# A change to a kernel

A Trainium2 kernel in raw Bass. Each change is traced through the code before it is run; then its result is given, and at the end why.

## The inputs

From the reference program:

~~~python
D_MODEL = 2048
BATCH = 1
SEQ = 512
DEPTH = 1
DEC_BATCH = 8
DEC_SEQ = 4
PAST_LEN = 4096
PAGE_SIZE = 128
N_META = 16
H_A = 4
DH_A = 128
D_A = H_A * DH_A
H_IDX = 16
D_IDX = 64
TOPK_MAX = 256
N_BUCKETS = 32
MAX_DIST = 128
Q_BLOCK = 128
H_B = 12
P_B = 64
D_B = H_B * P_B
N_B = 128
G_B = 2
CONV_W = 4
CONV_B = D_B + 2 * G_B * N_B
H_C = 6
DK_C = 128
DV_C = 128
D_C = H_C * DV_C
CONV_C = 2 * H_C * DK_C + H_C * DV_C
D_MIX = D_A + D_B + D_C
D_FF = 4 * D_MODEL
CHUNK = 64
EPS = 1e-6
ATTN_SCALE = DH_A ** -0.5
IDX_SCALE = (H_IDX * D_IDX) ** -0.5
SPLIT_SIZES = (D_A, D_A, D_A, H_IDX * D_IDX, D_IDX, H_IDX, D_B, CONV_B, H_B, CONV_C, D_C, H_C, H_C)
N_IN = sum(SPLIT_SIZES)
kernel_name = "hybrid_dsa_ssd_gdn_decode_step"
~~~

The reference program's inputs, by name, type and shape:

~~~text
x_prompt: float32 [1, 512, 2048]
x_sample: float32 [8, 4, 2048]
cache_k: float32 [1, 320, 128, 4, 128]
cache_v: float32 [1, 320, 128, 4, 128]
cache_kidx: float32 [1, 320, 128, 64]
page_table: int32 [8, 32]
state_ssm_conv: float32 [1, 8, 3, 1280]
state_ssm: float32 [1, 8, 12, 64, 128]
state_gdn_conv: float32 [1, 8, 3, 2304]
state_gdn: float32 [1, 8, 6, 128, 128]
meta_tokens: float32 [16, 2048]
rel_bias: float32 [32, 4]
norm_mix: float32 [1, 2048]
w_in: float32 [1, 2048, 7784]
q_norm: float32 [1, 128]
k_norm: float32 [1, 128]
ssm_conv_w: float32 [1, 4, 1280]
ssm_conv_b: float32 [1, 1280]
ssm_dt_bias: float32 [1, 12]
ssm_A_log: float32 [1, 12]
ssm_D: float32 [1, 12]
ssm_norm: float32 [1, 768]
gdn_conv_w: float32 [1, 4, 2304]
gdn_dt_bias: float32 [1, 6]
gdn_A_log: float32 [1, 6]
gdn_norm: float32 [1, 128]
w_out: float32 [1, 2048, 2048]
norm_mlp: float32 [1, 2048]
w_up: float32 [1, 2048, 8192]
w_down: float32 [1, 8192, 2048]
~~~

## The kernel

This version passes the check below. Parts that the changes do not touch are left out, as marked.

~~~python
from collections import namedtuple
from contextlib import ExitStack
import numpy as np
import concourse.bass as bass
from concourse import mybir
F32 = mybir.dt.float32
U32 = mybir.dt.uint32
I32 = mybir.dt.int32
ALU = mybir.AluOpType
ACT = mybir.ActivationFunctionType
AX = mybir.AxisListType
AP = bass.AP
P = 128
# ... lines 14 to 16 left out
TP = SEQ + META
DB, DT = 8, 4
TS = DB * DT
TOK = TP + TS
HALF = TOK // 2
# ... lines 22 to 33 left out
NCONV = (CB + CC) // P
# ... lines 35 to 43 left out
R_QI, R_CONV = 0, 1024
# ... lines 45 to 123 left out
class LoadAndNorm:
    def __init__(self, nc, dram, sb):
        self.nc, self.dram, self.sb = nc, dram, sb
    def enter(self, ctx, stage, ps):
        sem = lambda n: ctx.enter_context(self.nc.semaphore(f"ln_{n}"))
        sbuf = lambda n, s: ctx.enter_context(self.nc.sbuf_tensor(f"ln_{n}", s, F32))
        self.xT, self.first3, self.tile = sbuf("xT", [P, KT, TOK]), sbuf("x_tok", [P, 3, D]), sbuf("tile", [P, 4, TOK])
        self.ss, self.rstd = sbuf("ss", [P, 5]), sbuf("rstd", [P, TOK])
        self.stage, self.turn_ps, self.rstd_ps = stage, ps[4:8], ps[2:4]
        self.x_in = [sem(f"x_in{i}") for i in range(5)]
        (self.turned, self.evac, self.saved, self.squared, self.root, self.inv, self.spread, self.rstd_ready, self.gained,
         self.h_hi, self.lo_even, self.lo_odd) = (sem(n) for n in (
             "turned", "evac", "saved", "squared", "root", "inv", "spread", "rstd_ready", "gained", "h_hi",
             "lo_even", "lo_odd"))
# ... lines 138 to 147 left out
    def sync(self, sp):
        for i in range(5):
            for row, n, name, src in tile_rows(i):
                a = self.dram[name] if name == "meta_tokens" else self.dram[name].rearrange("a b d -> (a b) d")
                sp.dma_start(self.x_tok(i)[row:row + n, :], a[src:src + n, :]).then_inc(self.x_in[i], 16)
# ... lines 153 to 156 left out
        ident = self.sb["ident"]
# ... lines 158 to 179 left out
        h, sb = self.sb["h"], self.sb
# ... lines 181 to 187 left out
        for rows, cols in ((slice(0, P), slice(0, 4)), (slice(0, TAIL), slice(4, 5))):
# ... lines 189 to 205 left out
        for rows, cols in ((slice(0, P), slice(0, 4)), (slice(0, TAIL), slice(4, 5))):
# ... lines 207 to 227 left out
    def tile_low(self, pool, k):
        h = self.sb["h"]
# ... lines 230 to 236 stand in the diff
    with ExitStack() as ctx:
        sem = lambda n: ctx.enter_context(nc.semaphore(f"{tag}_{n}"))
        stage = ctx.enter_context(nc.sbuf_tensor(f"{tag}_stage", [P, 4, CH], F32))
        ps = [ctx.enter_context(nc.psum_tensor(f"{tag}_ps{n}", [P, CH], F32)) for n in range(banks)]
        raw_in, hi_ready, split = ([sem(f"{n}{q}") for q in range(PARTS)] for n in ("raw_in", "hi_ready", "split"))
        product, stepped, evac = sem("product"), sem("stepped"), sem("evac")
        stored = [sem(f"stored{n}") for n in range(4)]
        if front:
            front.enter(ctx, stage, ps)
# ... lines 246 to 253 stand in the diff
            return token_ps[b % len(token_ps)] if side and b < feature_out else ps[(b - feature_out) % banks]
        def bank_free(pe, b):
            if side and b < feature_out:
                if b >= len(token_ps):
                    pe.wait_ge(evac, b - len(token_ps) + 1)
            elif b - feature_out >= banks:
                pe.wait_ge(evac, b - banks + 1)
            elif feature_out:
                pe.wait_ge(evac, feature_out)
# ... lines 263 to 284 left out
        def _(sp):
            if front:
                front.sync(sp)
            for n, ld in enumerate(loads):
                half = ld.kn // PARTS
                for q in range(PARTS):
                    if n:
                        sp.wait_ge(split[q], n)
                    at = 0
                    for col, width in ld.segs:
                        k0 = ld.k0 + half * q
                        src = dram["w_in"][0, P * k0:P * (k0 + half), col:col + width]
                        dst = raw[:, q, whole(q, n)].rearrange("p (k w) -> p k w", k=half)[:, :, at:at + width]
                        sp.dma_start(dst, src.rearrange("(k p) w -> p k w", p=P)).then_inc(raw_in[q], 16)
                        at += width
                if front and n == 1:
# ... lines 301 to 306 stand in the diff
        def _(pe):
            if front:
                front.tensor(pe)
            for n, ld in enumerate(loads):
# ... lines 311 to 317 left out
                if ld.kind == "F":
                    for k in range(KT):
                        wait_for_split(k)
                        for a, x in ((0, 0), (0, 1), (1, 0)):
                            for y in range(2):
                                first, last = k == 0 and a == x == 0, k == KT - 1 and a == 1
                                if first:
                                    bank_free(pe, b + y)
                                ins = pe.matmul(bank_of(b + y)[:, 0:HALF], piece(a, k), f32r(h[:, x, k, two_halves(y)]),
# ... lines 327 to 352 left out
        def _(act):
# ... lines 354 to 362 left out
            if front:
                front.roots_out(act)
                for k in range(KT):
                    front.tile_high(act, k)
                    if k % 4 == 0 and k:
                        high(k // 4)
            else:
# ... lines 370 to 376 stand in the diff
                    else:
                        rows, cols = slice(0 if x < 4 else 64, P), ld.width
# ... lines 379 to 397 stand in the diff
                front.turn_out(dve)
                for k in range(KT):
                    front.tile_parts(dve, k)
            spent, work = 0, side.vector(dve) if side else iter(())
# ... lines 402 to 411 stand in the diff
            low(pool, 0)
            if front:
                for k in range(0, KT, 2):
                    front.tile_low(pool, k)
# ... lines 416 to 424 left out
class Chain:
    def __init__(self, eng, sem):
        self.eng, self.sem, self.n = eng, sem, 0
    def __call__(self, ins):
        self.n += 1
        ins.then_inc(self.sem, 1)
        self.eng.wait_ge(self.sem, self.n)
# ... lines 432 to 442 stand in the diff
        sbuf = lambda n, s: ctx.enter_context(nc.sbuf_tensor(n, s, F32))
        R = 4
        xp = sbuf("conv_x", [P, R, XW])
# ... lines 446 to 465 stand in the diff
        rate = sbuf("g_rate", [P, 18])
        by_block = sbuf("g_by_block", [P, 9, 18])
        squares, rn = sbuf("g_squares", [P, 2 * HC, P]), sb["rn"]
        ps = ctx.enter_context(nc.psum_tensor("g_ps", [P, 5, 36], F32))
        pe_ps = ctx.enter_context(nc.psum_tensor("g_el", [P, 13, 18], F32))
        g_par_in, cleared, raw_in, g_chain, exp_u, ln_w, exp_b, rate_ready, g_ready, sums, cums, done = (
            sem(f"g_{n}") for n in ("par_in", "cleared", "raw_in", "chain", "exp_u", "ln_w", "exp_b", "rate_ready",
# ... lines 473 to 477 left out
        def _(sp):
            sp.dma_start(par[:, :, :], dram["conv_par"]).then_inc(par_in, 16)
            sp.dma_start(state[:, :, :, :], dram["conv_state"]).then_inc(par_in, 16)
            def gate_inputs():
                for dst, name, at, n in ((bias, "ssm_dt_bias", 0, 12), (bias, "gdn_dt_bias", 12, 6),
                                         (alog, "ssm_A_log", 0, 12), (alog, "gdn_A_log", 12, 6),
                                         (sb["ssm_d"], "ssm_D", 0, 12)):
                    sp.dma_start(dst[:, at:at + n], dram[name][0].partition_broadcast(P)).then_inc(g_par_in, 16)
                sp.dma_start(sb["upto"][:, :], consts["c_upto"]).then_inc(g_par_in, 16)
                sp.dma_start(sb["same"][:, :], consts["c_same"]).then_inc(g_par_in, 16)
                sp.dma_start(sb["members"][:, :], consts["c_members"]).then_inc(g_par_in, 16)
                sp.wait_ge(cleared, 1)
                for i in range(5):
                    rows = slice(P * i, P * i + NT[i])
# ... lines 492 to 504 stand in the diff
                sp.dma_start(dram[prompt][0, 0], last3_t[0:3, at:at + n]).then_inc(saved, 16)
                sp.dma_start(dram[sample][0].rearrange("b j f -> (b j) f"), last3_t[3:27, at:at + n]).then_inc(saved, 16)
            sp.wait_ge(saved, 64)
        @block.gpsimd
        def _(pool):
            pool.memset(raw[:, :, :], 0.0).then_inc(cleared, 1)
            for n in range(R):
                last = pool.memset(xp[:, n, 0:3], 0.0)
# ... lines 513 to 537 stand in the diff
            def tokens_out(f):
                n, turn = nth[strips[f]], before(f)
                act.wait_ge(turned, turn + 1)
# ... lines 541 to 543 left out
            def gate_steps(f):
# ... lines 545 to 559 left out
                if 0 <= i < 5:
                    n = NT[i]
                    act.wait_ge(small_out, before(AT_SQUARES - 2))
                    if i:
                        act.wait_ge(summed, i)
                    act.activation(squares[0:n, :, :], sb["tm"][0:n, i, T_GQ:T_GV].rearrange("p (h e) -> p h e", h=12),
# ... lines 566 to 578 stand in the diff
                gate_steps(f)
            act.wait_ge(summed, 5)
            act.activation(rn[:, :, :], rn[:, :, :], ACT.Sqrt, bias=sb["eps"][:, 0:1]).then_inc(root, 1)
        @block.vector
        def _(dve):
# ... lines 584 to 590 stand in the diff
                if f == AT_GATES:
                    step(dve.memset(rn[:, :, :], 1.0))
# ... lines 593 to 606 left out
                if f == AT_GATES + 4:
# ... lines 608 to 617 left out
                    for b in range(9):
                        ins = dve.tensor_scalar(by_block[0:TAIL, b, :], g[0:TAIL, 4, :], sb["members"][0:TAIL, b:b + 1], None,
# ... lines 620 to 632 left out
                if 0 <= i < 5:
                    n = NT[i]
                    dve.wait_ge(sq_ready, i + 1)
# ... lines 636 to 652 stand in the diff
            gate_step(dve.tensor_scalar(rn[:, :, 0:6], rn[:, :, 0:6], float(DK) ** -0.5, None, ALU.mult))
        @block.tensor
        def _(pe):
            ident = sb["ident"]
            def turn(f):
# ... lines 658 to 664 stand in the diff
            def gate_sums():
                pe.wait_ge(g_ready, 1)
# ... lines 667 to 671 left out
                    if i < 4:
                        pe.matmul(pe_ps[:, i, :], sb["ones"][:, :], g[:, i, :], start=True, stop=True)
# ... lines 674 to 684 stand in the diff
                    gate_sums()
def bc(ap, shape):
    return ap.broadcast_to(shape)
# ... lines 688 to 700 left out
def scans(nc, dram, consts, sb):
    with ExitStack() as ctx:
        sem = lambda n: ctx.enter_context(nc.semaphore(f"sc_{n}"))
        sbuf = lambda n, s: ctx.enter_context(nc.sbuf_tensor(f"sc_{n}", s, F32))
# ... lines 705 to 1112 left out
        sem = lambda n: ctx.enter_context(nc.semaphore(f"tl_{n}"))
        sbuf = lambda n, s: ctx.enter_context(nc.sbuf_tensor(f"tl_{n}", s, F32))
# ... lines 1115 to 1136 left out
        zeroed = sem("zeroed")
# ... lines 1138 to 1140 left out
        loaded, saved = sem("loaded"), sb["states_saved"]
# ... lines 1142 to 1507 left out
        sem = lambda n: ctx.enter_context(nc.semaphore(f"gn_{n}"))
# ... lines 1509 to 1588 left out
    while any(at is not None for at in due):
# ... lines 1590 to 1603 left out
        sem = lambda n: ctx.enter_context(nc.semaphore(f"ao_{n}"))
        sbuf = lambda n, s: ctx.enter_context(nc.sbuf_tensor(f"ao_{n}", s, F32))
# ... lines 1606 to 1628 left out
        x_in, x_out = ([sem(f"{n}{q}") for q in range(4)] for n in ("x_in", "x_out"))
        raw_in, hi_ready, split = ([sem(f"{n}{q}") for q in range(PARTS)] for n in ("raw_in", "hi_ready", "split"))
        f32r = lambda ap: ap.bitcast(F32R)
        rows, keys = [P, P, P, P, TAILP], [P * (i + 1) for i in range(4)] + [TP]
# ... lines 1633 to 1661 left out
        bank = lambda step: s_ps[first_use[step] % 2]
# ... lines 1663 to 2048 left out
NROW = TS * HA
NSEL = TOPS + DT
SEG = PAST // 2
# ... lines 2052 to 2056 left out
TOKEN_LOADS = 24
# ... lines 2058 to 2065 left out
    own = (h[:, None, None] == np.arange(HA)[None, :, None]) & (b[:, None, None] == np.arange(TS)[None, None, :] // DT)
    rows = np.concatenate([(np.arange(P) % 32)[:, None], (PAST + t)[:, None], h[:, None] == np.arange(HA),
                           b[:, None] == np.arange(DB), own.reshape(NROW, NROW)], axis=1)
# ... lines 2069 to 2072 left out
R_MOD, R_QPOS, R_HEAD, R_BATCH, R_OWN = 0, 1, 2, 2 + HA, 2 + HA + DB
T_REP, T_CAUSAL, T_NEWPOS = 0, NROW, NROW + DT
def sample_scores(nc, dram, consts, sb):
    with ExitStack() as ctx:
        sem = lambda n: ctx.enter_context(nc.semaphore(f"ss_{n}"))
        sbuf = lambda n, s, t=F32: ctx.enter_context(nc.sbuf_tensor(f"ss_{n}", s, t))
# ... lines 2079 to 2081 left out
        raw, laid = sbuf("raw", [P, GR, 2, 4 * DI]), sbuf("laid", [P, 2, 4, 2, DI])
# ... lines 2083 to 2125 left out
            step(dve.tensor_scalar(ptf[:, :], ptf[:, :], 32.0, sb["c_rows"][:, R_MOD:R_MOD + 1], ALU.mult, ALU.add))
# ... lines 2127 to 2163 left out
            dve.tensor_tensor(sc[seg, SEG:], c_ps[0][seg, 0:DT], sb["c_toks"][seg, T_CAUSAL:T_CAUSAL + DT], ALU.add
                              ).then_inc(s["sc_out"], 1)
# ... lines 2166 to 2236 left out
    def __init__(self, nc, dram, sb):
        self.nc, self.dram, self.sb = nc, dram, sb
    def enter(self, ctx, attend):
        names = ("in", "sq", "chain", "summed", "root", "normed", "turned", "out", "saved")
        self.s = {n: ctx.enter_context(self.nc.semaphore(f"si_{n}")) for n in names}
        self.chosen = ctx.enter_context(self.nc.semaphore("cf_chain"))
        self.gains, self.ss = attend.gains[0:TS, :, :], attend.ss[0:TS, :]
        self.sq = attend.prod[0:TS, :, :].rearrange("p x (h e) -> p (x h) e", e=DH)
        self.ps = attend.o_ps[:, 0:8 * TS].rearrange("p (x t) -> p x t", x=8)
    def vector(self, dve):
        s, sb, gains, ss, ps = self.s, self.sb, self.gains, self.ss, self.ps
# ... lines 2248 to 2275 left out
    def sync(self, sp, n, stored):
        s, sb, dram = self.s, self.sb, self.dram
        if n == 16:
            sp.wait_ge(stored[0], 32)
            sp.wait_ge(stored[1], 48)
            sp.wait_ge(stored[2], 64)
            sp.dma_start(sb["s_qkv"][:, :], dram["projN"][TP:TOK, 0:3 * DA]).then_inc(s["in"], 16)
            for x, name in enumerate(("q_norm", "k_norm")):
                sp.dma_start(self.gains[:, x, :], dram[name][0].partition_broadcast(TS)).then_inc(s["in"], 16)
            sp.dma_start(sb["relh"][:, :], AP(tensor=dram["rel_bias_t"].tensor, offset=dram["rel_bias_t"].offset,
                                              ap=[[0, TS], [32, HA], [1, 32]])).then_inc(s["in"], 16)
            sp.dma_start(sb["pages"][:, :], AP(tensor=dram["page_table"].tensor, offset=dram["page_table"].offset,
                                               ap=[[PAGES, DB], [0, DT], [1, PAGES]])).then_inc(s["in"], 16)
        if n == 23:
            sp.wait_ge(s["normed"], 1)
            sp.dma_start(dram["q_rows"], sb["s_qkv"][:, 0:DA]).then_inc(s["saved"], 16)
            sp.wait_ge(self.chosen, 3 * TOPS // 8)
            upper = rows_of(1)
            sp.dma_start(sb["best_b"][:, :], sb["best"][upper, :]).then_inc(s["saved"], 16)
            sp.dma_start(sb["idx_b"][:, :], sb["idx"][upper, :]).then_inc(s["saved"], 16)
# ... lines 2296 to 2311 left out
class ChooseThenAttend:
    def __init__(self, nc, dram, consts, sb):
        self.choose, self.attend = Choose(nc, dram, sb), AttendSample(nc, dram, consts, sb)
        self.dve_lows = TOKEN_LOADS + DVE_LOWS
    def enter(self, ctx):
        self.attend.enter(ctx)
        self.choose.enter(ctx, self.attend)
        self.token_banks = [self.attend.dead_bank]
    def sync(self, sp, n):
        if n < TOKEN_LOADS:
            self.choose.sync(sp, n, self.stored)
        else:
            if n == TOKEN_LOADS:
                sp.wait_ge(self.choose.s["saved"], 48)
            self.attend.sync(sp, n - TOKEN_LOADS)
    def tensor(self, pe, place):
        if place < 2 * TOKEN_LOADS:
            self.choose.tensor(pe, place)
        else:
            if place == 2 * TOKEN_LOADS:
                pe.wait_ge(self.choose.s["out"], 1)
            self.attend.tensor(pe, place - 2 * TOKEN_LOADS)
    def scalar(self, act, place):
        if place < 2 * TOKEN_LOADS:
            self.choose.scalar(act, place)
        else:
            self.attend.scalar(act, place - 2 * TOKEN_LOADS)
    def gpsimd(self, pool):
        return self.attend.gpsimd(pool)
    def pool_steps(self, n):
        return self.attend.pool_steps(n - TOKEN_LOADS) if n > TOKEN_LOADS else 0
    def vector(self, dve):
        spent = 0
        for share in self.choose.vector(dve):
            spent += share
            yield share
        yield SHARE * TOKEN_LOADS - spent
# ... lines 2349 to 2354 stand in the diff
        self.nc, self.dram, self.consts, self.sb = nc, dram, consts, sb
    def enter(self, ctx):
        nc = self.nc
        sbuf = lambda n, s, t=F32: ctx.enter_context(nc.sbuf_tensor(f"as_{n}", s, t))
# ... lines 2359 to 2362 left out
        self.drop, self.bias, self.near, self.dist = (
            sbuf(n, [P, w]) for n, w in (("drop", 32), ("bias", NSEL), ("near", NSEL), ("dist", NSEL)))
        self.rows, self.qb, self.prod = sbuf("rows", [P, RING, DA]), sbuf("qb", [P, 4, DA]), sbuf("prod", [P, 2, DA])
        self.lt, self.own, self.p_t = sbuf("lt", [P, 2, NROW]), sbuf("own", [P, NROW]), sbuf("p_t", [P, 2, NROW])
# ... lines 2367 to 2396 left out
        self.N = len(self.units)
# ... lines 2398 to 2406 left out
        s, N = self.s, self.N
# ... lines 2408 to 2426 left out
    def sync(self, sp, n):
        queued = lambda n: min(TS, (self.gathers_by(n - 1) + 1) // 2)
        for j in range(queued(n - 1), queued(n)):
            if j >= 4:
                sp.wait_ge(self.s["multiplied"], 2 * (j - 3))
            sp.dma_start(self.qb[:, j % 4, :], self.dram["q_rows"][j].partition_broadcast(P)).then_inc(self.q_in[j % 4], 16)
        if n == FIRST_TILE:
            for x, name in enumerate(("q_norm", "k_norm")):
                sp.dma_start(self.gains[:, x, :], self.dram[name][0].partition_broadcast(P)).then_inc(self.s["gains_in"], 16)
        i = n - FIRST_TILE - 5
        if 0 <= i < 5:
            flat = lambda name: self.dram[name].rearrange("a b t h d -> (a b t) (h d)")
            rows = NT[i] if i < 4 else TAILP
            sp.wait_ge(self.s["normed"], i + 1)
            sp.dma_start(flat("k_prompt")[P * i:P * i + rows, :], self.qk[i % 3][0:rows, DA:]).then_inc(self.k_saved[i % 3], 16)
            if i == 4:
                sp.dma_start(flat("k_sample"), self.qk[i % 3][TAILP:TAIL, DA:]).then_inc(self.k_saved[i % 3], 16)
        if n == FIRST_TILE + 9:
            sp.wait_ge(self.s["qk_turned"], 4)
            sp.wait_ge(self.k_saved[0], 32)
            sp.dma_start(self.onehot, self.consts["c_onehot"]).then_inc(self.s["bias_in"], 16)
        i = n - FIRST_TILE - 2
        if 0 <= i < 5:
            tok = slice(P * i, P * i + NT[i])
            if i < 3:
                sp.wait_ge(self.s["multiplied"], self.N)
            else:
                sp.wait_ge(self.s["qk_turned"], i - 2)
                sp.wait_ge(self.k_saved[i % 3], 16)
            sp.dma_start(self.qk[i % 3][0:NT[i], :], self.dram["projN"][tok, 0:2 * DA]).then_inc(self.qk_in[i % 3], 16)
            if i == 0:
                sp.wait_ge(self.s["near_done"], 1)
                sp.dma_start(self.rb[:, :], self.dram["rel_bias"]).then_inc(self.s["bias_in"], 16)
            for x in range(2):
                sp.dma_start(self.ki2[i % 3][0:NT[i], x, :], self.dram["projN"][tok, N_KI:N_KI + DI]).then_inc(self.qk_in[i % 3], 16)
# ... lines 2462 to 2471 left out
    def vector(self, dve):
        s, N, sb = self.s, self.N, self.sb
        pos, dead, phys, hit, capped, jump = self.pos, self.dead, self.phys, self.hit, self.capped, self.jump
        bias, near, dist, drop, p, o, prod = self.bias, self.near, self.dist, self.drop, self.p, self.o, self.prod
# ... lines 2476 to 2483 left out
        first, backwards = rows_of(0), lambda ap: AP(tensor=ap.tensor, offset=ap.offset + TOPS - 1,
                                                     ap=[list(ap.ap[0]), [-1, TOPS]])
# ... lines 2486 to 2500 left out
        step(dve.tensor_copy(pos[:, TOPS:], sb["c_toks"][first, T_NEWPOS:T_NEWPOS + DT]))
# ... lines 2502 to 2535 left out
        own = self.own[:, :]
# ... lines 2537 to 2563 left out
        dve.wait_ge(s["pv"], N)
        step(dve.tensor_scalar(o[:, :], self.o_ps[:, 0:DH], col(R_HEAD), None, ALU.mult))
        for h in range(1, HA):
            ins = dve.scalar_tensor_tensor(out=o[:, :], in0=self.o_ps[:, DH * h:DH * (h + 1)], scalar=col(R_HEAD + h),
                                           in1=o[:, :], op0=ALU.mult, op1=ALU.add)
            if h < HA - 1:
                step(ins)
            else:
# ... lines 2572 to 2580 stand in the diff
        return range(VALUES * group, min(self.N, VALUES * (group + 1))) if group >= 0 else range(0)
    def scalar(self, act, place):
        s = self.s
# ... lines 2584 to 2635 left out
        s, sb, N, eye = self.s, self.sb, self.N, self.sb["ident"]
# ... lines 2637 to 2701 left out
GJ = 4
# ... lines 2703 to 2713 left out
    at = {"11": 2, "12": 0, "21": 1, "22": 3, "sum": 4, "spare": 5}
# ... lines 2715 to 2717 left out
        at = {"11": at["spare"], "12": at["11"], "21": at["sum"], "22": at["21"], "sum": at["12"], "spare": at["22"]}
    return out
def output_and_mlp(nc, dram, sb):
    with ExitStack() as ctx:
        sem = lambda n: ctx.enter_context(nc.semaphore(f"om_{n}"))
        sbuf = lambda n, s: ctx.enter_context(nc.sbuf_tensor(f"om_{n}", s, F32))
        x, hc, ring = sbuf("x", [P, KT, TM]), sbuf("hc", [P, 7, 2, 8, HM]), sbuf("ring", [P, SLOTS, 2, PIECE])
        raw, small = sbuf("raw", [P, 6, PIECE]), sbuf("small", [P, 5 * HM])
        ps = ctx.enter_context(nc.psum_tensor("om_ps", [P, BANKS, CH], F32))
        raw_in = [sem(f"raw_in{n}") for n in range(6)]
        hid_in = [[sem(f"hid_in{b}_{c}") for c in range(7)] for b in range(2)]
        x_in, x_saved, x_back = ([sem(f"{n}{q}") for q in range(4)] for n in ("x_in", "x_saved", "x_back"))
# ... lines 2730 to 2743 left out
        rows = x[:, 4:16, :].rearrange("p k (a t) -> p (k a) t", a=2)
# ... lines 2745 to 2760 left out
        def bank_of(q, idx):
            return {1: 2, 3: 4, 5: 4}.get(idx, alpha(q))
# ... lines 2763 to 2986 left out
                    dve.tensor_tensor(at["sum"], at["21"], at["22"], ALU.add).then_inc(s_done, 1)
# ... lines 2988 to 3144 left out
        def _(act):
# ... lines 3146 to 3210 left out
            for n in range(piece(0, 2), piece(QUADS, 3)):
                q, idx = divmod(n - OUT_PIECES, 7)
                done_q, done = divmod(n - OUT_PIECES - 3, 7)
                if n == piece(0, 3):
                    act.wait_ge(summed, KT)
                    act.activation(rstd.rearrange("p (a t) -> p a t", a=2), ps[:, 6:8, 0:HM], ACT.Sqrt,
                                   bias=sb["eps"][:, 0:1], scale=1.0 / D).then_inc(rooted, 1)
# ... lines 3218 to 3225 left out
            for i in range(5):
                act.wait_ge(tm_out, 4 * i + 4)
                yp, ys, stage = dram["y_prompt"][0], dram["y_sample"].rearrange("b t d -> (b t) d"), y_tok(i)
                if i < 4:
                    act.dma_start(yp[P * i:P * (i + 1), :], stage).then_inc(y_out[i], 16)
                else:
                    act.dma_start(ys, stage[0:TS, :]).then_inc(y_out[i], 16)
            for i in range(5):
                act.wait_ge(y_out[i], 16)
# ... lines 3235 to 3240 stand in the diff
        for name, cols in (("ident", P), ("ones", P), ("eps", 1)):
            sb[name] = sbuf(name, [P, cols])
        sb["g_mix"], sb["g_mlp"] = sbuf("g_mix", [P, KT]), sbuf("g_mlp", [P, KT])
        sb["gathered"] = [ctx.enter_context(nc.semaphore(f"gathered{n}")) for n in range(RING + 9)]
        sb["states_saved"] = ctx.enter_context(nc.semaphore("states_saved"))
        sb["mix_saved"] = ctx.enter_context(nc.semaphore("mix_saved"))
        const_in = sb["const_in"] = ctx.enter_context(nc.semaphore("const_in"))
        sb["n_const"] = 4
        with nc.Block() as block:
            @block.sync
            def _(sp):
                sp.dma_start(sb["ident"][:, :], consts["c_ident"]).then_inc(const_in, 16)
                sp.dma_start(sb["ones"][:, :], consts["c_ones"]).then_inc(const_in, 16)
# ... lines 3254 to 3258 left out
        with ExitStack() as projection:
            own = lambda n, s, t=F32: projection.enter_context(nc.sbuf_tensor(n, s, t))
            sb["h"], sb["w_ring"] = own("h", [P, 2, KT, TOK]), own("w_ring", [P, 2, 2, CHUNK_W])
            sb["w_raw"] = own("w_raw", [P, PARTS, CHUNK_W // PARTS])
# ... lines 3263 to 3276 stand in the diff
            own = lambda n, s: mixers.enter_context(nc.sbuf_tensor(n, s, F32))
            for name, shape in (("g", [P, 5, 18]), ("dt", [P, 5, 12]), ("beta", [P, 5, 6]), ("cum", [P, 5, 36]),
# ... lines 3279 to 3282 left out
            with ExitStack() as inputs:
                own = lambda n, s: inputs.enter_context(nc.sbuf_tensor(n, s, F32))
# ... lines 3285 to 3315 left out
def kernel(**inputs):
# ... lines 3317 to 3321 left out
    arrays, dram, consts = {}, {}, {}
    def given(name, a):
        arrays[name] = a
        return nc.dram_tensor(name, a.shape, _mybir.dt.from_np(a.dtype), kind="ExternalInput").ap()
# ... lines 3326 to 3330 left out
    taps = _np.concatenate([inputs["ssm_conv_w"][0], inputs["gdn_conv_w"][0]], axis=1)
    bias = _np.concatenate([inputs["ssm_conv_b"][0], _np.zeros(CC, _np.float32)])
    conv = _np.concatenate([taps, bias[None]], axis=0).reshape(5, NCONV, P).transpose(2, 1, 0)
    dram["conv_par"] = given("in_conv_par", _np.ascontiguousarray(conv))
    state = _np.concatenate([inputs["state_ssm_conv"][0], inputs["state_gdn_conv"][0]], axis=2)
    state = state.reshape(DB, 3, NCONV, P).transpose(3, 2, 0, 1)
# ... lines 3337 to 3341 left out
        consts[name] = given(name, a)
    for name, shape in _OUTS:
        dram[name] = nc.dram_tensor(f"out_{name}", shape, F32, kind="ExternalOutput").ap()
    dram["projT"] = nc.dram_tensor("projT", (R_CONV + NCONV * P, TOK), F32).ap()
    dram["projN"] = nc.dram_tensor("projN", (TOK, NTM), F32).ap()
    dram["skew"] = nc.dram_tensor("skew", (HA, P * 768), F32).ap()
# ... lines 3348 to 3353 left out
~~~

## The check

Each version is built for the chip and then run in the instruction-level simulator with its race detector on. The run must end, and the outputs must be finite and agree with the reference within bounds. A version can fail by a data race, a semaphore race, a deadlock, NaN or inf, wrong values, a read of memory that it has not written, or a refusal by the build. The simulator fills memory that was never written with NaN and refuses most reads of bytes that still belong to an earlier tile.

## Change 1, to the kernel above

~~~diff
--- before.py
+++ after.py
@@ -230,7 +230,82 @@
         pool.wait_ge(self.h_hi, k + 1)
         pool.tensor_tensor(h[:, 1, k, :].bitcast(F32R), self.tile[:, k % 4, :], h[:, 0, k, :], ALU.subtract
                            ).then_inc(self.lo_even, 1)
-def project_in(nc, dram, sb, plan, tag, banks, side=None, front=None):
+RAW = 3 + TOK
+XW = RAW + DB * 7
+YW = XW - 3
+AHEAD = range(19, 27)
+class ConvAhead:
+    def __init__(self, nc, dram, sb, first_load):
+        self.nc, self.dram, self.sb, self.first_load = nc, dram, sb, first_load
+    def enter(self, ctx):
+        sem = lambda n: ctx.enter_context(self.nc.semaphore(f"ca_{n}"))
+        sbuf = lambda n, s: ctx.enter_context(self.nc.sbuf_tensor(f"ca_{n}", s, F32))
+        self.x = self.sb["ssc_all"][:, 0:3 * XW].rearrange("p (r w) -> p r w", r=3)
+        self.y, self.par, self.state = sbuf("y", [P, 2, YW]), sbuf("par", [P, len(AHEAD), 5]), sbuf("state", [P, len(AHEAD), DB, 3])
+        self.par_in, self.zeroed, self.evac, self.laid, self.tapped, self.conv, self.silu = (
+            sem(n) for n in ("par_in", "zeroed", "evac", "laid", "tapped", "conv", "silu"))
+        self.chain = sem("chain")
+        self.tail_saved = [sem(f"tail_saved{n}") for n in range(3)]
+        self.y_saved = [sem(f"y_saved{n}") for n in range(2)]
+    def strip(self, n):
+        f = n - self.first_load
+        return f - AHEAD.start if f in AHEAD else None
+    def sync(self, sp):
+        sp.dma_start(self.par[:, :, :], self.dram["conv_par"][:, AHEAD.start:AHEAD.stop, :]).then_inc(self.par_in, 16)
+        sp.dma_start(self.state[:, :, :, :], self.dram["conv_state"][:, AHEAD.start:AHEAD.stop]).then_inc(self.par_in, 16)
+    def zero(self, dve):
+        for r in range(3):
+            last = dve.memset(self.x[:, r, 0:3], 0.0)
+        last.then_inc(self.zeroed, 1)
+    def evict(self, act, a, y, bank, evac):
+        if y == 0:
+            if a == 0:
+                act.wait_ge(self.zeroed, 1)
+            if a >= 3:
+                act.wait_ge(self.conv, a - 2)
+                act.wait_ge(self.tail_saved[a % 3], 16 * (a // 3))
+        act.activation(self.x[:, a % 3, 3 + HALF * y:3 + HALF * (y + 1)], bank[:, 0:HALF], ACT.Copy).then_inc(evac, 1)
+    def first_tap(self, act, a, evac, evicted):
+        x = self.x[:, a % 3]
+        own = x[:, RAW:XW].rearrange("p (b c) -> p b c", c=7)
+        new = x[:, 3 + TP:RAW].rearrange("p (b c) -> p b c", c=DT)
+        rows = slice(R_CONV + P * (AHEAD.start + a), R_CONV + P * (AHEAD.start + a + 1))
+        act.wait_ge(evac, evicted)
+        act.dma_start(self.dram["projT"][rows, TP - 3:TOK], x[:, TP:RAW]).then_inc(self.tail_saved[a % 3], 16)
+        if a == 0:
+            act.wait_ge(self.par_in, 32)
+        act.activation(own[:, :, 0:3], self.state[:, a], ACT.Copy)
+        act.activation(own[:, :, 3:7], new, ACT.Copy).then_inc(self.laid, 1)
+        act.wait_ge(self.laid, a + 1)
+        if a >= 2:
+            act.wait_ge(self.y_saved[a % 2], 16 * (a // 2))
+        act.activation(self.y[:, a % 2, :], x[:, 0:YW], ACT.Identity, bias=self.par[:, a, 4:5], scale=self.par[:, a, 0:1]
+                       ).then_inc(self.tapped, 1)
+    def taps(self, dve, a):
+        y, x = self.y[:, a % 2, :], self.x[:, a % 3]
+        dve.wait_ge(self.tapped, a + 1)
+        for i in range(1, 4):
+            ins = dve.scalar_tensor_tensor(out=y, in0=x[:, i:i + YW], scalar=self.par[:, a, i:i + 1], in1=y,
+                                           op0=ALU.mult, op1=ALU.add)
+            if i < 3:
+                ins.then_inc(self.chain, 1)
+                dve.wait_ge(self.chain, 2 * a + i)
+        ins.then_inc(self.conv, 1)
+    def finish(self, act, a):
+        y = self.y[:, a % 2, :]
+        own = y[:, RAW:RAW + DB * 7 - 3]
+        act.wait_ge(self.conv, a + 1)
+        act.activation(y[:, 0:TP], y[:, 0:TP], ACT.Silu)
+        src = AP(tensor=own.tensor, offset=own.offset, ap=[list(own.ap[0]), [7, DB], [1, DT]])
+        act.activation(y[:, TP:TOK].rearrange("p (b t) -> p b t", t=DT), src, ACT.Silu).then_inc(self.silu, 1)
+        act.wait_ge(self.silu, a + 1)
+        act.dma_start(self.dram["convT"][:, a, :], y[:, 0:TOK]).then_inc(self.y_saved[a % 2], 16)
+    def saved(self, act):
+        for r in range(3):
+            act.wait_ge(self.tail_saved[r], 16 * len(AHEAD[r::3]))
+        for r in range(2):
+            act.wait_ge(self.y_saved[r], 16 * len(AHEAD[r::2]))
+def project_in(nc, dram, sb, plan, tag, banks, side=None, front=None, ahead=None):
     h, ring, raw = sb["h"], sb["w_ring"], sb["w_raw"]
     loads = loads_of(plan)
     N = len(loads)
@@ -246,8 +321,12 @@
         if side:
             side.enter(ctx)
             side.stored = stored
+        if ahead:
+            ahead.enter(ctx)
+        strip = lambda n: ahead.strip(n) if ahead else None
         outputs = lambda ld: 2 if ld.kind == "F" else 5 if ld.step == 3 else 0
         first_out = [sum(outputs(ld) for ld in loads[:n]) for n in range(N + 1)]
+        staged_until = [sum(outputs(ld) for m, ld in enumerate(loads[:n]) if strip(m) is None) for n in range(N + 1)]
         feature_out = min((first_out[n] for n in range(N) if loads[n].kind == "F"), default=0) if side else 0
         token_ps = ps + (side.token_banks if side else [])
         def bank_of(b):
@@ -301,6 +380,8 @@
                     front.store_x(sp)
                 if side:
                     side.sync(sp, n)
+                if ahead and n == TOKEN_LOADS:
+                    ahead.sync(sp)
             if front:
                 sp.wait_ge(front.saved, 16)
         @block.tensor
@@ -370,7 +451,11 @@
                 high(1)
             for n, ld in enumerate(loads):
                 for x in range(outputs(ld)):
-                    b = first_out[n] + x
+                    b, at = first_out[n] + x, staged_until[n] + x
+                    if strip(n) is not None:
+                        act.wait_ge(product, b + 1)
+                        ahead.evict(act, strip(n), x, bank_of(b), evac)
+                        continue
                     if ld.kind == "F":
                         rows, cols, kept = slice(0, P), HALF, slice(0, P)
                         dst = dram["projT"][ld.row:ld.row + P, two_halves(x)]
@@ -379,19 +464,25 @@
                         kept = slice(0 if x < 4 else P - TAIL, P)
                         dst = dram["projN"][P * x:P * x + NT[x], ld.row:ld.row + cols]
                     act.wait_ge(product, b + 1)
-                    if b >= 4:
-                        act.wait_ge(stored[b % 4], 16 * (b // 4))
-                    act.activation(stage[rows, b % 4, 0:cols], bank_of(b)[rows, 0:cols], ACT.Copy).then_inc(evac, 1)
+                    if at >= 4:
+                        act.wait_ge(stored[at % 4], 16 * (at // 4))
+                    act.activation(stage[rows, at % 4, 0:cols], bank_of(b)[rows, 0:cols], ACT.Copy).then_inc(evac, 1)
                     act.wait_ge(evac, b + 1)
-                    act.dma_start(dst, stage[kept, b % 4, 0:cols]).then_inc(stored[b % 4], 16)
+                    act.dma_start(dst, stage[kept, at % 4, 0:cols]).then_inc(stored[at % 4], 16)
                 if side:
                     side.scalar(act, 2 * n)
                 if (4 if front else 2) <= n + 2 < N:
                     high(n + 2)
+                if strip(n) is not None:
+                    ahead.first_tap(act, strip(n), evac, first_out[n + 1])
+                if n and strip(n - 1) is not None:
+                    ahead.finish(act, strip(n - 1))
                 if side:
                     side.scalar(act, 2 * n + 1)
             for n in range(4):
-                act.wait_ge(stored[n], 16 * ((first_out[N] - n + 3) // 4))
+                act.wait_ge(stored[n], 16 * ((staged_until[N] - n + 3) // 4))
+            if ahead:
+                ahead.saved(act)
         @block.vector
         def _(dve):
             if front:
@@ -402,10 +493,18 @@
             for n in range(4 if front else 1, N):
                 if low_on_dve(n):
                     low(dve, n)
+                if strip(n) == 0:
+                    ahead.zero(dve)
+                if strip(n - 2) is not None:
+                    ahead.taps(dve, strip(n - 2))
                 while side and spent < SHARE * n:
                     spent += next(work, SHARE)
+            if strip(N - 2) is not None:
+                ahead.taps(dve, strip(N - 2))
             for _ in work:
                 pass
+            if side:
+                side.saved(dve)
         @block.gpsimd
         def _(pool):
             work = side.gpsimd(pool) if side else iter(())
@@ -432,11 +531,8 @@
 F_B, F_C, F_Q = 6, 8, 10
 T_X, T_B, T_GQ, T_GK, T_GV = 0, 6 * P, 8 * P, 14 * P, 20 * P
 TM_COLS = 26 * P
-RAW = 3 + TOK
-XW = RAW + DB * 7
-YW = XW - 3
-AT_GATES, AT_SQUARES = 4, 18
-STRIP_GROUPS = (3, 4, 2, 5, 0, 1, 6)
+AT_GATES, AT_SQUARES, L3_AT = 4, 14, 10
+STRIPS = (10, 11, 12, 19, 13, 14, 15, 20, 16, 17, 18, 21, 6, 7, 22, 8, 9, 23, 0, 1, 24, 2, 3, 25, 4, 5, 26, 27)
 def convolve(nc, dram, consts, sb):
     with ExitStack() as ctx:
         sem = lambda n: ctx.enter_context(nc.semaphore(n))
@@ -446,20 +542,25 @@
         y = sbuf("conv_y", [P, 2, YW])
         par, state = sbuf("conv_par", [P, NCONV, 5]), sbuf("conv_state", [P, NCONV, DB, 3])
         feat = sbuf("conv_feat", [P, R, TOK])
-        last3 = sbuf("conv_last3", [P, R, 27])
+        xlast, last3 = sbuf("conv_xlast", [P, NCONV, 9 * DT]), sbuf("conv_last3", [P, NCONV, 27])
         last3_t = sbuf("conv_last3_t", [27, NCONV * P])
         big = [ctx.enter_context(nc.psum_tensor(f"conv_big{n}", [P, 4, P], F32)) for n in range(2)]
         small = [ctx.enter_context(nc.psum_tensor(f"conv_small{n}", [P, P], F32)) for n in range(2)]
         l3 = [ctx.enter_context(nc.psum_tensor(f"conv_l3_{n}", [P, 4, P], F32)) for n in range(2)]
         par_in, zeroed = sem("conv_par_in"), sem("conv_zeroed")
-        x_in = [sem(f"conv_x_in{n}") for n in range(R)]
+        x_in, feat_in = [sem(f"conv_x_in{n}") for n in range(R)], [sem(f"conv_feat_in{n}") for n in range(R)]
+        xlast_in, last3_ready = sem("conv_xlast_in"), sem("conv_last3_ready")
         laid, first, conv, act_ready, turned = sem("laid"), sem("first_tap"), sem("conv_done"), sem("silu_ready"), sem("turned")
         small_out, l3_turned, l3_out, saved, chain = (
             sem("small_out"), sem("l3_turned"), sem("l3_out"), sem("conv_saved"), sem("conv_chain"))
         turned_f = [f for f in range(NCONV) if not F_C <= f < F_Q]
         nth = {f: n for n, f in enumerate(turned_f)}
-        strips = [4 * group + n for group in STRIP_GROUPS for n in range(4)]
+        strips = STRIPS
         before = lambda at: sum(f in nth for f in strips[0:at])
+        own_before = lambda at: sum(f not in AHEAD for f in strips[0:at])
+        brought = lambda at: strips[at] in AHEAD
+        nth_in_slot = lambda at: sum(brought(g) for g in range(at % R, at + 1, R))
+        own_at = [at for at in range(NCONV) if not brought(at)]
         dest = lambda at: sb["bcT"][:, strips[at] - F_B, :] if F_B <= strips[at] < F_Q else feat[:, at % R, :]
         raw, bias, alog = sbuf("g_raw", [P, 5, 24]), sbuf("g_bias", [P, 18]), sbuf("g_alog", [P, 18])
         z, u, w, lw, t = (sbuf(f"g_{n}", [P, 5, 18]) for n in "z u w lw t".split())
@@ -492,13 +593,21 @@
                     sp.dma_start(raw[0:NT[i], i, 0:12], dram["projN"][rows, N_DT:N_DT + 12]).then_inc(raw_in, 16)
                     sp.dma_start(raw[0:NT[i], i, 12:24], dram["projN"][rows, N_A:N_A + 12]).then_inc(raw_in, 16)
             for f in range(NCONV):
-                if f >= R:
-                    sp.wait_ge(conv, f - R + 1)
-                    sp.wait_ge(laid, f - R + 1)
-                sp.dma_start(xp[:, f % R, 3:RAW], dram["projT"][R_CONV + P * strips[f]:R_CONV + P * (strips[f] + 1), :]
-                             ).then_inc(x_in[f % R], 16)
+                if brought(f):
+                    if f >= R:
+                        sp.wait_ge(turned, before(f - R + 1))
+                    sp.dma_start(feat[:, f % R, :], dram["convT"][:, strips[f] - AHEAD.start, :]).then_inc(feat_in[f % R], 16)
+                else:
+                    k = own_before(f)
+                    if k >= R:
+                        sp.wait_ge(conv, k - R + 1)
+                    sp.dma_start(xp[:, k % R, 3:RAW], dram["projT"][R_CONV + P * strips[f]:R_CONV + P * (strips[f] + 1), :]
+                                 ).then_inc(x_in[k % R], 16)
                 if f == R - 1:
                     gate_inputs()
+                if f == 2 * R - 1:
+                    sp.dma_start(xlast[:, :, 0:9 * DT - 1], dram["projT"][R_CONV:R_CONV + NCONV * P, TP - 3:TOK].rearrange(
+                        "(f p) t -> p f t", p=P)).then_inc(xlast_in, 16)
             sp.wait_ge(l3_out, NCONV // 4)
             outs = [("ssm_conv_prompt", "ssm_conv_sample", 0, CB), ("gdn_conv_prompt", "gdn_conv_sample", CB, CC)]
             for prompt, sample, at, n in outs:
@@ -513,25 +622,26 @@
             last.then_inc(zeroed, 1)
             pool.wait_ge(par_in, 32)
             pool.wait_ge(zeroed, 1)
-            for f in range(NCONV):
-                x, own = xp[:, f % R], xp[:, f % R, RAW:XW].rearrange("p (b c) -> p b c", c=7)
+            for k, f in enumerate(own_at):
+                x, own = xp[:, k % R], xp[:, k % R, RAW:XW].rearrange("p (b c) -> p b c", c=7)
                 new = x[:, 3 + TP:RAW].rearrange("p (b c) -> p b c", c=DT)
-                pool.wait_ge(x_in[f % R], 16 * (f // R + 1))
-                if f >= R:
-                    pool.wait_ge(l3_turned, f - R + 1)
+                pool.wait_ge(x_in[k % R], 16 * (k // R + 1))
                 pool.tensor_copy(own[:, :, 0:3], state[:, strips[f], :, :])
-                pool.tensor_copy(own[:, :, 3:7], new)
-                pool.tensor_copy(last3[:, f % R, 0:3], x[:, TP:TP + 3])
-                pool.tensor_copy(last3[:, f % R, 3:27].rearrange("p (b c) -> p b c", c=3), new[:, :, 1:4]
-                                 ).then_inc(laid, 1)
+                pool.tensor_copy(own[:, :, 3:7], new).then_inc(laid, 1)
+                if k == R + 2:
+                    pool.wait_ge(xlast_in, 16)
+                    pool.tensor_copy(last3[:, :, :].rearrange("p f (b c) -> p f b c", c=3),
+                                     xlast[:, :, :].rearrange("p f (b c) -> p f b c", c=DT)[:, :, :, 0:3]
+                                     ).then_inc(last3_ready, 1)
         @block.scalar
         def _(act):
             def silu(f):
+                k = own_before(f)
                 if strips[f] in nth and f >= R:
                     act.wait_ge(turned, before(f - R + 1))
-                act.wait_ge(conv, f + 1)
-                act.activation(dest(f)[:, 0:TP], y[:, f % 2, 0:TP], ACT.Silu)
-                own = y[:, f % 2, RAW:RAW + DB * 7 - 3]
+                act.wait_ge(conv, k + 1)
+                act.activation(dest(f)[:, 0:TP], y[:, k % 2, 0:TP], ACT.Silu)
+                own = y[:, k % 2, RAW:RAW + DB * 7 - 3]
                 src = AP(tensor=own.tensor, offset=own.offset, ap=[list(own.ap[0]), [7, DB], [1, DT]])
                 act.activation(dest(f)[:, TP:TOK].rearrange("p (b t) -> p b t", t=DT), src, ACT.Silu
                                ).then_inc(act_ready, 1)
@@ -566,13 +676,14 @@
                                    ACT.Square).then_inc(sq_ready, 1)
             act.wait_ge(par_in, 32)
             for f in range(NCONV + 2):
-                if f < NCONV:
-                    act.wait_ge(laid, f + 1)
-                    if f >= 2:
-                        act.wait_ge(act_ready, f - 1)
-                    act.activation(y[:, f % 2, :], xp[:, f % R, 0:YW], ACT.Identity, bias=par[:, strips[f], 4:5],
+                if f < NCONV and not brought(f):
+                    k = own_before(f)
+                    act.wait_ge(laid, k + 1)
+                    if k >= 2:
+                        act.wait_ge(act_ready, k - 1)
+                    act.activation(y[:, k % 2, :], xp[:, k % R, 0:YW], ACT.Identity, bias=par[:, strips[f], 4:5],
                                    scale=par[:, strips[f], 0:1]).then_inc(first, 1)
-                if 1 <= f <= NCONV:
+                if 1 <= f <= NCONV and not brought(f - 1):
                     silu(f - 1)
                 if f >= 2 and strips[f - 2] in nth:
                     tokens_out(f - 2)
@@ -584,7 +695,7 @@
             step, gate_step = Chain(dve, chain), Chain(dve, g_chain)
             def last3_copy(g):
                 dve.wait_ge(l3_turned, 4 * g + 4)
-                dve.tensor_copy(last3_t[:, 4 * STRIP_GROUPS[g] * P:4 * (STRIP_GROUPS[g] + 1) * P].rearrange("p (a b) -> p a b", a=4),
+                dve.tensor_copy(last3_t[:, 4 * g * P:4 * (g + 1) * P].rearrange("p (a b) -> p a b", a=4),
                                 l3[g % 2][0:27, :, :]).then_inc(l3_out, 1)
             def gate_steps(f):
                 step = gate_step
@@ -636,17 +747,18 @@
                     dve.tensor_reduce(rn[0:n, i, :], squares[0:n, :, :], AX.X, ALU.add).then_inc(summed, 1)
             dve.wait_ge(par_in, 32)
             for f in range(NCONV + 2):
-                if f < NCONV:
-                    dve.wait_ge(first, f + 1)
+                if f < NCONV and not brought(f):
+                    k = own_before(f)
+                    dve.wait_ge(first, k + 1)
                     for i in range(1, 4):
-                        ins = dve.scalar_tensor_tensor(out=y[:, f % 2, :], in0=xp[:, f % R, i:i + YW],
-                                                       scalar=par[:, strips[f], i:i + 1], in1=y[:, f % 2, :],
+                        ins = dve.scalar_tensor_tensor(out=y[:, k % 2, :], in0=xp[:, k % R, i:i + YW],
+                                                       scalar=par[:, strips[f], i:i + 1], in1=y[:, k % 2, :],
                                                        op0=ALU.mult, op1=ALU.add)
                         if i < 3:
                             step(ins)
                     ins.then_inc(conv, 1)
-                if f >= 4 and f % 4 == 0:
-                    last3_copy(f // 4 - 1)
+                if f >= L3_AT + 3 and (f - L3_AT - 3) % 2 == 0 and (f - L3_AT - 3) // 2 < NCONV // 4:
+                    last3_copy((f - L3_AT - 3) // 2)
                 gate_steps(f)
             dve.wait_ge(root, 1)
             gate_step(dve.reciprocal(rn[:, :, :], rn[:, :, :]))
@@ -658,7 +770,10 @@
                 n = before(f)
                 if n >= 2:
                     pe.wait_ge(small_out, n - 1)
-                pe.wait_ge(act_ready, f + 1)
+                if brought(f):
+                    pe.wait_ge(feat_in[f % R], 16 * nth_in_slot(f))
+                else:
+                    pe.wait_ge(act_ready, own_before(f) + 1)
                 for i in range(4):
                     pe.transpose(big[n % 2][:, i, :], dest(f)[:, P * i:P * (i + 1)], ident[:, :])
                 pe.transpose(small[n % 2][0:TAIL, :], dest(f)[:, 512:TOK], ident[:, :]).then_inc(turned, 1)
@@ -674,11 +789,13 @@
                 pe.matmul(pe_ps[:, 4:13, :], sb["ones"][0:TAIL, :], by_block[0:TAIL, :, :], start=True, stop=True
                           ).then_inc(sums, 1)
             for f in range(NCONV + 1):
-                if f < NCONV:
-                    pe.wait_ge(laid, f + 1)
-                    if f % 4 == 0 and f >= 8:
-                        pe.wait_ge(l3_out, f // 4 - 1)
-                    pe.transpose(l3[f // 4 % 2][0:27, f % 4, :], last3[:, f % R, :], ident[:, :]).then_inc(l3_turned, 1)
+                for c in range(2 * (f - L3_AT), 2 * (f - L3_AT) + 2):
+                    if 0 <= c < NCONV:
+                        if c == 0:
+                            pe.wait_ge(last3_ready, 1)
+                        if c % 4 == 0 and c >= 8:
+                            pe.wait_ge(l3_out, c // 4 - 1)
+                        pe.transpose(l3[c // 4 % 2][0:27, c % 4, :], last3[:, c, :], ident[:, :]).then_inc(l3_turned, 1)
                 if f >= 1 and strips[f - 1] in nth:
                     turn(f - 1)
                 if f == AT_GATES + 6:
@@ -2349,6 +2466,8 @@
         dve.wait_ge(self.choose.s["saved"], 48)
         for share in self.attend.vector(dve):
             yield share
+    def saved(self, dve):
+        self.attend.saved(dve)
 class AttendSample:
     dve_lows = DVE_LOWS
     def __init__(self, nc, dram, consts, sb):
@@ -2572,9 +2691,10 @@
                 ins.then_inc(s["o_ready"], 1)
         dve.wait_ge(s["o_turned"], 1)
         dve.tensor_copy(self.oT[:, :, :], self.t_ps.rearrange("p (t h) -> p h t", h=HA)).then_inc(s["oT_ready"], 1)
+    def saved(self, dve):
         for n, count in enumerate((32, 48, 16)):
             dve.wait_ge(self.k_saved[n], count)
-        dve.wait_ge(s["att_saved"], 16 * 5)
+        dve.wait_ge(self.s["att_saved"], 16 * 5)
         for n in range(2):
             dve.wait_ge(self.skewed[n], 32)
     def values(self, group):
@@ -3235,6 +3355,7 @@
 def build(nc, dram, consts):
     with ExitStack() as ctx:
         dram["attT"] = nc.dram_tensor("attT", (P, 9 * TOK), F32).ap()
+        dram["convT"] = nc.dram_tensor("convT_scratch", (P, len(AHEAD), TOK), F32).ap()
         dram["hid"] = nc.dram_tensor("hid_scratch", (P, UPS * 14 * HM), F32).ap()
         sbuf = lambda n, s, t=F32: ctx.enter_context(nc.sbuf_tensor(n, s, t))
         sb = {}
@@ -3263,14 +3384,16 @@
             plan = chunk_plan()
             project_in(nc, dram, sb, plan[0:3], "pi", BANKS, front=LoadAndNorm(nc, dram, sb))
             own = lambda n, s, t=F32: projection.enter_context(nc.sbuf_tensor(f"sm_{n}", s, t))
-            for name, shape in (("ssc", [2 * TS, SEG + DT]), ("c_rows", [P, R_OWN + NROW]), ("c_toks", [2 * TS, T_NEWPOS + DT]),
+            for name, shape in (("ssc_all", [P, SEG + DT]), ("c_rows", [P, R_OWN + NROW]), ("c_toks", [2 * TS, T_NEWPOS + DT]),
                                 ("s_qkv", [TS, 3 * DA]), ("s_qT", [P, NROW]), ("s_kT", [P, NROW]), ("relh", [P, 32]),
                                 ("best", [2 * TS, TOPS]), ("best_b", [TS, TOPS])):
                 sb[name] = own(name, shape)
             sb["pages"], sb["idx"] = own("pages", [TS, PAGES], I32), own("idx", [2 * TS, TOPS], U32)
             sb["idx_b"] = own("idx_b", [TS, TOPS], U32)
+            sb["ssc"] = sb["ssc_all"][0:2 * TS, :]
             sample_scores(nc, dram, consts, sb)
-            project_in(nc, dram, sb, plan[3:], "pm", 4, side=ChooseThenAttend(nc, dram, consts, sb))
+            project_in(nc, dram, sb, plan[3:], "pm", 4, side=ChooseThenAttend(nc, dram, consts, sb),
+                       ahead=ConvAhead(nc, dram, sb, TOKEN_LOADS))
         clear_semaphores(nc, sb)
         handed = ctx.enter_context(ExitStack())
         with ExitStack() as mixers:
~~~

### Trace

1. Hunks in order.
- `ConvAhead` added: x aliases `ssc_all`; new y, par and state in SBUF; 13 semaphores `ca_*`.
- `project_in`: `ahead`, `strip`, `staged_until`; stage slot and `stored` index change from b to `at`; evict, first_tap, finish, zero and taps are placed in the loops; `ahead.sync` at n == 24; `side.saved(dve)` at the end.
- `convolve`: new STRIPS order, AT_SQUARES 18 to 14, L3_AT 10; `xlast` and a full `last3`; `feat_in`, `xlast_in`, `last3_ready`; own strips counted by k, brought strips DMA'd into `feat`.
- Attend: final waits move out of the generator.
- `build`: `convT` DRAM; `ssc_all` [P, 2052], `ssc` its rows 0:64.

2. Sizes. TOK = 560, TP = 528, RAW = 563, XW = 619, YW = 616. Three x slots take 1857 of 2052 floats. Slot columns: memset 0:3, evict 3:283 and 283:563, own 563:619 by two copies. Taps read i..i+616, at most 619, so all columns are written. y gets 0:616.

3. Which loads are strips? `strip(n)` = n-24-19, so n = 43..50 gives a = 0..7. NCONV = 10+18 = 28, so N = 52 if the loads are 24 token plus 28 feature ones in strip order. The plan's lines are left out; `TOKEN_LOADS = 24` and one F load per 128 rows fit. `taps` at n = 45..51 covers a = 0..6, and the line after the loop covers a = 7. `finish` at n = 44..51 covers all eight.

4. x reuse. Evict a=3 waits `conv` 3-2 = 1 (taps of 0 done) and `tail_saved[0]` 16. a=7: `conv` 5 (taps of 4), `tail_saved[1]` 32 (a=1, 4). Act's own reads of the slot precede `tapped`, which precedes `conv`. Ordered.

5. Is `ssc` dead when x is written? `zero` runs on DVE at n = 43; the while loop has by then spent at least SHARE*42, beyond the padding to SHARE*24, so Choose's vector work has ended and `wait_ge(saved, 48)` has been issued or is next. Act waits `zeroed`. A later reader of `ssc` in Attend would be in unseen lines; none is printed.

6. first_tap: `act.wait_ge(evac, evicted)` with first_out[n+1] covers both evictions. Tail DMA x[TP:RAW], 35 columns, goes to projT TP-3:TOK, also 35. The copies increment `laid` on the second, and ScalarE is strict FIFO per the Trainium skill's tensor-engine page; the wait follows. y slot: a=2 waits `y_saved[0]` 16, a=7 waits `y_saved[1]` 48 (a=1,3,5). finish(a-2) is issued an iteration earlier. Good.

7. taps: `chain` per strip gains 2; waits 2a+1, 2a+2. a=7: 15, 16, reached exactly. DVE reads par after `tapped`, which follows act's `par_in` wait of 32 (two DMAs, full count). Operands are all SBUF fp32 on all partitions, so no quadrant mismatch.

8. finish: source starts at 563, last index 563+49+3 = 615, inside the written 616. Destination 528:560 does not overlap the source. `silu` wait precedes the DMA. End waits: tail 48, 48, 32 for lengths 3, 3, 2; y 64 each. They match, so convT and the tails have landed before the next phase.

9. Stage ring. b and `at` agree through load 42; the strips skip 16 outputs; load 51 uses the continued `at`, waiting stored[at%4] 16*(at//4). The final counts use `staged_until[N]`. Choose's waits at n = 16 concern token outputs, where `at` = b. `evac` still advances in b order, so `bank_free` holds.

10. Can act and DVE lock? finish(a) is in act iteration 44+a and needs DVE iteration 45+a, which first runs low(45+a). That needs high(45+a), issued in act iteration 43+a; ring reuse needs PE load 43+a, whose banks need evictions of iteration 41+a. No cycle there. For a=7, taps come before `for _ in work`. The moved Attend waits now come after them, so they cannot hold taps(7). Remaining question: DVE side work through iteration 44+a must not wait on act places after finish. Those share sizes are in omitted lines; nothing printed shows such a wait.

11. convolve counting. Brought positions: 3, 7, 11, 14, 17, 20, 23, 26. xp uses k: f=5 has k=4, waits `conv` 1. The removed `laid` wait is implied: conv k+1 follows `first` k+1, which follows `laid` k+1. last3 now has a place for every strip and is written once, with PE waiting for `last3_ready`, so the removed PE and pool waits are not needed for it.

12. feat slots. f=7 waits turned ≥ before(4) = 4, so the slot 3 transpose of position 3 is done. f=14 waits turned for positions 0..10. PE waits: slot 3 counts 1, 2, 3, 4 at 3, 7, 11, 23; slot 2 counts 1, 2 at 14, 26; slots 1 and 0 count 1. Successive DMAs on one semaphore are separated by the turn that waited for the former. silu of an own strip waits before(f-R+1), which also covers a brought occupant.

13. y reuse: at f own index k waits `act_ready` k-1. silu(k-2) was issued at its position+1, at most f-1. For f=4 (k=3, after brought 3): index 1 at position 1, silu at f=2. Good. PE waits own_before(f)+1, last 20 for 27.

14. xlast. DMA fills 0:35 of 36; the copy takes columns 4b..4b+2, last 34, so column 35 is never read. b=0 gives the prompt's last three, b≥1 tokens 1..3 of each batch, as new[1:4] did. GpSimd copy has partition plus three free dims, SBUF only. Pool waits `xlast_in` at k=6 (f=8); SP sends it at f=7 after turned ≥ 4, which needs only earlier strips. No cycle.

15. l3: c = 0..27 over f = 10..23. DVE copies g = 0..6 at f = 13..25. PE at f=14 (c=8) waits `l3_out` 1 from DVE f=13, which needs act's first tap of 13, which needs turn(10) or so from PE f=11. At f=22 (c=24) `l3_out` 5 comes from DVE f=21, needing act iteration 21, tokens_out(18), PE f=19. Fine. last3_t is in natural strip order, `4*g*P`.

16. AT_SQUARES: the first 12 STRIPS are 10..21, all GQ and GK strips; `before(12)` = 12. At act f=14 tokens_out(12) has been issued. The order is right. STRIPS is a permutation of 0..27.

17. Space. pm grows by 4928+160+768 = 5856 bytes; ssc stays equal, as fewer partitions reserve the same bytes. convolve grows by 4032+3024-432 = 6624 bytes. Neither total can be formed. Thirteen more semaphores in pm and six in `convolve`; those totals are not visible either.

18. Weighing: no printed line shows a fault. The riskiest new access is the reuse of `ssc_all` as x, closed by `act.wait_ge(self.zeroed, 1)` after DVE's Choose work. What remains is a hang through unseen side places, or space. The forecast is a pass.

Verdict before the run: it passes the check (chance of passing: 77 in 100).

### Result

The version passed the check. It also gave the right result on a Trainium2 chip.

## Why change 1 passed

A near version deadlocked:

~~~text
DeadlockException: Deadlock detected!
simulate(): machine quiescent with 7 timeline(s) still parked — deadlock:
  Core 0: ACT waits for DVE, DVE waits for ACT.
  Core 0: ACT is stuck at I-8744 (Activation, kernel.py:298): ca_conv (Sem234) is 7 and must be >= 8. DVE I-9860 (TensorScalarPtr, kernel.py:288) would add 1, but comes 3 instructions after I-9855, where DVE is stuck.
  Core 0: DVE is stuck at I-9855 (EventSemaphore, just before kernel.py:288): as_skewed1 (Sem179) is 16 and must be >= 32. ACT I-8754 (DMACopy, kernel.py:2748) would add 16, but comes 6 instructions after I-8744, where ACT is stuck.
[cut]
~~~

From that version to this one:

~~~diff
--- before.py
+++ after.py
@@ -504,4 +504,6 @@
             for _ in work:
                 pass
+            if side:
+                side.saved(dve)
         @block.gpsimd
         def _(pool):
@@ -2465,4 +2467,6 @@
         for share in self.attend.vector(dve):
             yield share
+    def saved(self, dve):
+        self.attend.saved(dve)
 class AttendSample:
     dve_lows = DVE_LOWS
@@ -2688,7 +2692,8 @@
         dve.wait_ge(s["o_turned"], 1)
         dve.tensor_copy(self.oT[:, :, :], self.t_ps.rearrange("p (t h) -> p h t", h=HA)).then_inc(s["oT_ready"], 1)
+    def saved(self, dve):
         for n, count in enumerate((32, 48, 16)):
             dve.wait_ge(self.k_saved[n], count)
-        dve.wait_ge(s["att_saved"], 16 * 5)
+        dve.wait_ge(self.s["att_saved"], 16 * 5)
         for n in range(2):
             dve.wait_ge(self.skewed[n], 32)
~~~

The weakest place is the end of the DVE stream. `ahead.finish(act, strip(n - 1))` at n = 51 waits for `conv` 8. The taps that supply it are issued only after the DVE loop, by `if strip(N - 2) is not None:`. ACT issues `side.scalar(act, 2 * n + 1)` only after that finish.

In the near version the closing waits on `k_saved`, `att_saved` and `skewed` were the tail of Attend's generator. `spent += next(work, SHARE)` evidently ran that tail inside the loop, ahead of the last taps. The message shows it: DVE is stuck at I-9855 with `as_skewed1` at 16 of 32, three instructions before I-9860, which would raise `ca_conv` from 7 to 8. ACT is stuck at I-8744 on that 8, six instructions before I-8754, the DMA that would add the missing 16. That I-8754 belongs to the side's last ACT place is likely; its line is left out.

This version puts those waits in `saved`. `side.saved(dve)` comes after `ahead.taps(dve, strip(N - 2))` and after `for _ in work`, so ACT passes finish and issues the DMA. The rule comes from the code and the message: each queue runs in order, so a wait placed ahead of the increment that the peer needs closes a cycle when the peer can issue what that wait needs only after it has received the increment.

The trace in hindsight. The forecast was right. Step 10 decided it: it placed taps(7) before `for _ in work` and said of the moved waits "they cannot hold taps(7)", which is the near version's cycle. Step 3 rested on a guess at the omitted plan (N = 52); the message's `ca_conv` 7 of 8 agrees with eight strips. Steps 5, 10 and 17 left doubts on omitted lines: later readers of `ssc`, side waits on later ACT places, and space and semaphore totals. The simulator pass settles these for the build and the simulated schedule; the chip run gave the right result separately. Step 18 ranked the `ssc_all` reuse as riskiest, while the near run points at the waits of step 10.

To carry over. When new work on one engine is interleaved with a Python generator that also emits waits, check which waits its tail emits, and whether the peer must first receive an increment issued later on that same engine before it can issue what they wait for.
